# A change to a kernel

A Trainium2 kernel in Tile. Each change is traced through the code before it is run; then its result is given, and at the end why.

## The inputs

From the reference program:

~~~python
D_MODEL = 1024
BATCH = 1
SEQ = 512
DEPTH = 2
CHUNK = 64
EPS = 1e-6
HEAD_DIM = 64
ATTN_WIDTH = D_MODEL // 2
ATTN_HEADS = ATTN_WIDTH // HEAD_DIM
ROPE_DIM = HEAD_DIM // 4
ROPE_THETA = 500000.0
IDX_HEADS = 4
IDX_DIM = 64
IDX_SCALE = (IDX_DIM ** -0.5) * (IDX_HEADS ** -0.5)
TOPK_MAX = 256
QBLOCK = 64
CONV_WIDTH = D_MODEL // 2
CONV_GROUPS = 8
CONV_K = 3
N_BRANCH = 2
MLP_HIDDEN = 4 * D_MODEL
PROJ_SIZES = (ATTN_WIDTH, ATTN_WIDTH, ATTN_WIDTH, IDX_HEADS * IDX_DIM, IDX_DIM, IDX_HEADS,
              CONV_WIDTH, CONV_WIDTH, CONV_WIDTH, N_BRANCH * D_MODEL)
IN_COLS = sum(PROJ_SIZES)
DEPTH_2 = 1
ATTN_WIDTH_2 = D_MODEL // 2
ATTN_HEAD_DIM = 64
N_ATTN_HEADS = ATTN_WIDTH_2 // ATTN_HEAD_DIM
MLSTM_WIDTH = D_MODEL - ATTN_WIDTH_2
N_MLSTM_HEADS = 4
MLSTM_HEAD_DIM = MLSTM_WIDTH // N_MLSTM_HEADS
MLSTM_CHUNK = 64
CONV_WIDTH_2 = 4
DILATED_PATTERNS = ((128, 1), (512, 4), (2048, 16))
ATTN_BLOCK = 128
ATTN_SCALE = ATTN_HEAD_DIM ** -0.5
N_MOD = 6
def setup_inputs(seed=0):
    out = dict(first_inputs(seed))
    for name, value in second_inputs(seed + 1).items():
        if name != "x":
            out[name + "_2"] = value
    return out
def setup_inputs(seed=0):
    import zlib
    import numpy as np
    out = dict(_drawn_inputs(seed))
    spreads = {}
    factors = {'g_mix_2': 5.21,
     'b_conv_2': 64.0,
     'b_igate_2': 64.0,
     'q_norm_g_2': 8.0,
     'k_norm_g_2': 8.0,
     'mlstm_norm_g_2': 22.047,
     'g_ffn_2': 11.193}
    for name, (base, spread) in spreads.items():
        noise = np.random.default_rng([zlib.crc32(name.encode()), seed]).standard_normal(out[name].shape)
        drawn = base * np.exp(spread * noise) if base else spread * noise
        out[name] = __import__('jax').numpy.asarray(drawn.astype(out[name].dtype))
    for name, factor in factors.items():
        out[name] = (out[name] * factor).astype(out[name].dtype)
    return out
~~~

## The kernel

This version passes the check below. Parts that the changes do not touch are left out, as marked.

~~~python
import math
from collections import deque
from contextlib import ExitStack
import concourse.bass as bass
import concourse.tile as tile
from concourse import mybir
from concourse._compat import with_exitstack
F32 = mybir.dt.float32
F32R = mybir.dt.float32r
AF = mybir.ActivationFunctionType
ALU = mybir.AluOpType
PSUM = bass.MemoryType.PSUM
P = 128
T = 512
D = 1024
NT = T // P
KT = D // P
EPS = 1e-6
NEG = -1.0e30
INADM = -3.0e38
TAKEN = -3.3e38
TAKEN_CUT = -3.2e38
FF2 = 2816
C_NMIX, C_NMLP, C_NFIN, C_GMIX, C_GFFN = 0, 16, 32, 40, 48
# ... lines 25 to 27 left out
C_QG, C_KG = 120, 121
C_MG = 122
C_BADA = 126
C_GB = 174
C_C = 175
NCOLS = 183
K_ID, K_ONE, K_M0, K_RC, K_RS = 0, 128, 256, 384, 896
K_RES = 1408
K_DB = 1408
K_TRI, K_TRM, K_S32, K_O32 = 1920, 2048, 2176, 2208
K_SQ, K_SN = 2432, 2944
NCONST = 3456
class Prog:
    def __init__(self, split, ahead):
        self.items = []
        self.split = split
        self.ahead = ahead
    def run(self):
# ... lines 46 to 51 left out
        for kind, pay in self.items:
            if kind == "unit":
                while nxt < len(units) and nxt <= cur + self.ahead:
                    self.split(units[nxt])
                    nxt += 1
                cur += 1
                credit += rate
                while credit >= 1.0:
                    credit -= 1.0
                    if bg:
# ... lines 62 to 68 left out
            elif kind == "drain":
                while bg:
                    bg.popleft()()
def interleave(a, b):
# ... lines 73 to 75 left out
    for i, x in enumerate(a):
        out.extend(x)
        while j < nb and (j + 1) * na <= (i + 1) * nb:
            out.extend(b[j])
            j += 1
    while j < nb:
        out.extend(b[j])
        j += 1
    return out
@with_exitstack
def blocks_kernel(ctx: ExitStack, tc: tile.TileContext, a: dict, out: bass.AP, stop=None):
    nc = tc.nc
    dve, act, pe = nc.vector, nc.scalar, nc.tensor
    cp = ctx.enter_context(tc.tile_pool(name="cp", bufs=1))
    xp = ctx.enter_context(tc.tile_pool(name="xp", bufs=1))
    gp = ctx.enter_context(tc.tile_pool(name="gp", bufs=60))
    bp = ctx.enter_context(tc.tile_pool(name="bp", bufs=1))
    rawp = ctx.enter_context(tc.tile_pool(name="rawp", bufs=3))
    whp = ctx.enter_context(tc.tile_pool(name="whp", bufs=4))
    sp = ctx.enter_context(tc.tile_pool(name="sp", bufs=4))
    mmp = ctx.enter_context(tc.tile_pool(name="mmp", bufs=4, space=PSUM))
    atp = ctx.enter_context(tc.tile_pool(name="atp", bufs=3, space=PSUM))
    otp = ctx.enter_context(tc.tile_pool(name="otp", bufs=1, space=PSUM))
    uid = [0]
    def nm(s):
        uid[0] += 1
        return f"{s}_{uid[0]}"
    def slot(dt=F32, w=T):
        return gp.tile([P, w], dt, tag="g", name=nm("g"))
    def mmbank():
        return mmp.tile([P, T], F32, tag="mm", name=nm("mm"))
    def atbank():
        return atp.tile([P, T], F32, tag="at", name=nm("at"))
    def small(w, tag):
        return sp.tile([P, w], F32, tag=tag, name=nm(tag))
    cols = cp.tile([P, NCOLS], F32, name="cols")
    kon = cp.tile([P, K_RES], F32, name="kon")
    epsc = cp.tile([P, 1], F32, name="epsc")
    modc = cp.tile([P, 48], F32, name="modc")
    dve.memset(epsc, EPS)
    ident = kon[:, K_ID : K_ID + P]
    ones = kon[:, K_ONE : K_ONE + P]
    mask0 = kon[:, K_M0 : K_M0 + P]
    def col(c):
        return cols[:, c : c + 1]
    x = [xp.tile([P, T], F32, name=f"x{j}") for j in range(KT)]
    raws = {}
    def fetch(chunk):
        W, r0, kt, c0, cw = chunk
        raw = rawp.tile([P, kt, cw], F32, tag="raw", name=nm("raw"))
        nc.sync.dma_start(raw, W[r0 : r0 + kt * P, c0 : c0 + cw].rearrange("(k p) c -> p k c", p=P))
        return raw
    def split(u):
        chunk, k0, kn, cc0, ccn = u["src"]
        if id(chunk) not in raws:
            raws[id(chunk)] = fetch(chunk)
        raw = raws[id(chunk)][:, k0 : k0 + kn, cc0 : cc0 + ccn]
        hi = whp.tile([P, kn, ccn], F32R, tag="wh", name=nm("wh"))
        lo = whp.tile([P, kn, ccn], F32R, tag="wl", name=nm("wl"))
        act.copy(hi, raw)
        dve.tensor_sub(lo, raw, hi.bitcast(F32))
        u["hi"], u["lo"] = hi, lo
    prog = Prog(split, 2)
    I = prog.items
    def chunk(W, r0, kt, c0, cw):
        return [W, r0, kt, c0, cw]
    def halves(ch):
        us = []
        for c in range(0, ch[4], 256):
            us.append({"src": (ch, 0, ch[2], c, min(256, ch[4] - c))})
        return us
    def linear(W, row0, kts, c0, widths, xs, evac, parts_=1):
        pieces = []
        bank = {}
        total = sum(kts)
        cw = sum(widths)
        TW = T // parts_
        steps = []
        kbase = 0
        for kt in kts:
            ch = chunk(W, row0 + kbase * P, kt, c0, cw)
            us = halves(ch)
            steps.append((kbase, kt, us))
            kbase += kt
        for part in range(parts_):
            cs = slice(part * TW, (part + 1) * TW)
            for kbase, kt, us in steps:
                for u in us:
                    u0, un = u["src"][3], u["src"][4]
                    first = part == 0
                    off = 0
                    for j, w in enumerate(widths):
                        o = off - u0
                        off += w
                        if not 0 <= o < un:
                            continue
                        def emit(u=u, j=j, o=o, w=w, kb=kbase, kt=kt, cs=cs):
                            if kb == 0:
                                bank[j] = mmbank()
                            ps = bank[j][:w, :TW]
                            for k in range(kt):
                                hi, lo = xs(kb + k)
                                wh = u["hi"][:, k, o : o + w]
                                wl = u["lo"][:, k, o : o + w]
                                st = kb + k == 0
                                en = kb + k == total - 1
                                pe.matmul(ps, wh, hi[:, cs], start=st, stop=False)
                                pe.matmul(ps, wh, lo[:, cs], start=False, stop=False)
                                pe.matmul(ps, wl, hi[:, cs], start=False, stop=en)
                            if kb + kt == total:
                                evac(j, bank.pop(j)[:, :TW], cs)
                        pieces.append(([("unit", u)] if first else []) + [("do", emit)])
                        first = False
        return pieces
    def linear_tok(W, c0, xs, evac):
        pieces = []
        bank = {}
        for s in range(2):
            ch = chunk(W, s * 4 * P, 4, c0, 512)
            for h in range(2):
                u = {"src": (ch, 2 * h, 2, 0, 512)}
                for i in range(NT):
                    def emit(u=u, i=i, kb=4 * s + 2 * h):
                        if kb == 0:
                            bank[i] = mmbank()
                        ps = bank[i]
                        for k in range(2):
                            hi, lo = xs(kb + k)
                            xh = hi[:, i * P : (i + 1) * P]
                            xl = lo[:, i * P : (i + 1) * P]
                            wh = u["hi"][:, k, :]
                            wl = u["lo"][:, k, :]
                            pe.matmul(ps, xh, wh, start=kb + k == 0, stop=False)
                            pe.matmul(ps, xl, wh, start=False, stop=False)
                            pe.matmul(ps, xh, wl, start=False, stop=kb + k == KT - 1)
                        if kb + 2 == KT:
                            evac(i, bank.pop(i), slice(0, T))
                    pieces.append(([("unit", u)] if i == 0 else []) + [("do", emit)])
        return pieces
    def add(pieces):
        for p in pieces:
            I.extend(p)
    def do(f):
        I.append(("do", f))
    def flat(pieces):
        return [it for p in pieces for it in p]
    S = {}
    def hilo(src):
        hi = slot(F32R)
        lo = slot(F32R)
        act.copy(hi, src)
        dve.tensor_sub(lo, src, hi.bitcast(F32))
        return hi, lo
    def prep(key, j, gcol):
        hi = slot(F32R)
        lo = slot(F32R)
        act.activation(hi, x[j], AF.Copy, scale=gcol)
        dve.scalar_tensor_tensor(lo, x[j], gcol, hi.bitcast(F32), op0=ALU.mult, op1=ALU.subtract)
        S[key, j] = (hi, lo)
        square(key, j)
    def square(key, j, scale=1.0, cs=slice(0, T)):
        if j == 0:
            if (key, "ss") not in S:
                S[key, "ss"] = slot()
            act.activation(S[key, "ss"][:, cs], x[j][:, cs], AF.Square, scale=scale)
        else:
            sq = slot()
            act.activation(sq[:, cs], x[j][:, cs], AF.Square, scale=scale)
            dve.tensor_add(S[key, "ss"][:, cs], S[key, "ss"][:, cs], sq[:, cs])
    def rstd(key):
        ps = atbank()
        pe.matmul(ps, ones, S[key, "ss"], start=True, stop=True)
        sd = slot()
        act.activation(sd, ps, AF.Sqrt, bias=epsc, scale=1.0 / D)
        rs = slot()
        dve.reciprocal(rs, sd)
        S[key, "rs"] = rs
    SWAP = [(i + 8) % 16 if i < 16 else i for i in range(32)]
    def rope(ps, rows, outs):
        sh = slot()
        t = slot()
        dve.stream_shuffle(sh[:rows], ps[:rows], SWAP)
        dve.tensor_mul(t[:rows], ps[:rows], S["Cr"][:rows])
        dve.tensor_mul(sh[:rows], sh[:rows], S["Sr"][:rows])
        for o in outs:
            dve.tensor_add(o, t[:rows], sh[:rows])
    def attn_unit(pair, i, stacks, V, bias, O):
        st = {}
        W = (i + 1) * P
        def scores():
            qs, ql, ks = stacks[pair]
            WM = max(W, 2 * P)
            for hh in range(2):
                r = slice(64 * hh, 64 * hh + 64)
                ps = atbank()
                pe.matmul(ps[:, :WM], qs[hh][:, i * P : (i + 1) * P], ks[hh][:, :WM], start=True, stop=False)
                pe.matmul(ps[:, :WM], ql[r, i * P : (i + 1) * P], ks[hh][r, :WM], start=False, stop=True)
                s = slot()
                nmax = small(1, "nm")
                dve.tensor_tensor_reduce(
                    s[:, :W], ps[:, :W], bias(i), scale=-0.125, scalar=3.0e38,
                    op0=ALU.add, op1=ALU.min, accum_out=nmax,
                )
                den = small(1, "den")
                S["exp"] = act.activation(s[:, :W], s[:, :W], AF.Exp, bias=nmax, scale=-1.0, accum_out=den)
                rec = small(1, "rec")
                dve.reciprocal(rec, den)
                act.activation(s[:, :W], s[:, :W], AF.Copy, scale=rec)
                st[hh] = s
        def transp():
            for hh in range(2):
                ps = atbank()
                s = st.pop(hh)
                for j in range(i + 1):
                    pe.transpose(ps[:, j * P : (j + 1) * P], s[:, j * P : (j + 1) * P], ident)
                pt = slot()
                if hh == 0:
                    dve.tensor_copy(pt[:, :W], ps[:, :W])
                else:
                    act.copy(pt[:, :W], ps[:, :W])
                st["T", hh] = pt
        def product():
            if i == 0:
                S["ops"] = otp.tile([P, T], F32, tag="ot", name=nm("ot"))
            ops = S["ops"]
            for j in range(i + 1):
                for hh in range(2):
                    h = 2 * pair + hh
                    pe.matmul(
                        ops[64 * hh : 64 * hh + 64, i * P : (i + 1) * P],
                        V(j)[:, 64 * h : 64 * h + 64],
                        st["T", hh][:, j * P : (j + 1) * P],
                        start=j == 0,
                        stop=j == i,
                    )
            st.pop(("T", 0))
            st.pop(("T", 1))
            if i == NT - 1:
                O[pair] = hilo(ops)
                stacks.pop(pair)
        return scores, transp, product
    def parts(q32, k32):
        qs = [slot(F32R), slot(F32R)]
        ks = [slot(F32R), slot(F32R)]
        ql = slot(F32R)
        for hh in range(2):
            r = slice(64 * hh, 64 * hh + 64)
            o = slice(64 - 64 * hh, 128 - 64 * hh)
            act.copy(ks[hh][r], k32[r])
            act.copy(qs[hh][r], q32[r])
            dve.tensor_sub(ks[hh][o], k32[r], ks[hh][r].bitcast(F32))
            act.copy(qs[hh][o], q32[r])
            dve.tensor_sub(ql[r], q32[r], qs[hh][r].bitcast(F32))
        return qs, ql, ks
    def attn_pieces(q, k, V, bias, O):
        stacks = {}
        def stack(pair):
            def f():
                stacks[pair] = parts(q.pop(pair), k.pop(pair))
            return ("do", f)
        us = [attn_unit(a_, i, stacks, V, bias, O) for a_ in range(4) for i in range(NT)]
        n = len(us)
        pieces = []
        I.append(stack(0))
        for t in range(n + 2):
            p = []
            if t < n and t % NT == 1 and t // NT < 3:
                p.append(stack(t // NT + 1))
            if t < n:
                p.append(("do", us[t][0]))
            if 1 <= t <= n:
                p.append(("do", us[t - 1][1]))
            if t >= 2:
                p.append(("do", us[t - 2][2]))
            for it in p:
                pieces.append([it])
        return pieces
    def dma_in():
        nc.sync.dma_start(cols, a["cols"])
        for j in range(4):
            nc.sync.dma_start(x[j], a["xT"][j * P : (j + 1) * P, :])
        raws[id(first_chunk[0])] = fetch(first_chunk[0])
        for j in range(4, KT):
            nc.sync.dma_start(x[j], a["xT"][j * P : (j + 1) * P, :])
        nc.sync.dma_start(kon, a["const"][:, :K_RES])
        for j in range(KT):
            prep("n", j, col(C_NMIX + j))
    first_chunk = []
    def sqrt_table():
        with tc.issue_after(S["act"].ins):
            act.activation(small(1, "nm"), epsc, AF.Sqrt)
    def layer1(l, nextprep):
        W = a["w_in"][l]
        key = ("mix", l)
        def xs(k):
            return S["n", k]
        iq = {}
        iwc = {}
        def evA(j, ps, cs):
            if j < 2:
                t = slot()
                rope(ps, P, [t])
                ql = slot(F32R)
                for hh in range(2):
                    qs = slot(F32R)
                    r = slice(64 * hh, 64 * hh + 64)
                    o = slice(64 - 64 * hh, 128 - 64 * hh)
                    act.copy(qs[r], t[r])
                    act.copy(qs[o], t[r])
                    dve.tensor_sub(ql[r], t[r], qs[r].bitcast(F32))
                    iq[2 * j + hh] = (qs, ql)
            else:
                t = slot()
                rope(ps, 64, [t[0:64, :]])
                for hh in range(2):
                    ks = slot(F32R)
                    r = slice(64 * hh, 64 * hh + 64)
                    o = slice(64 - 64 * hh, 128 - 64 * hh)
                    act.copy(ks[r], t[0:64])
                    iq["k", hh] = ks
                    dve.tensor_sub(ks[o], t[0:64], iq["k", 0][0:64].bitcast(F32))
                iw = slot()
                dve.tensor_mul(iw[0:4, :], ps[64:68, :], S["n", "rs"][64:68, :])
                iq["w"] = iw
        def norm():
            rstd("n")
            rs = S["n", "rs"]
            Cr, Sr, rs2 = slot(), slot(), slot()
            dve.tensor_mul(Cr, kon[:, K_RC : K_RC + T], rs)
            dve.tensor_mul(Sr, kon[:, K_RS : K_RS + T], rs)
            S["Cr"], S["Sr"] = Cr, Sr
        def norm2():
            rs = S["n", "rs"]
            rs2 = slot()
            dve.tensor_mul(rs2, rs, rs)
            S["rs2"] = rs2
            rcol = small(NT, "rcol")
            for i in range(NT):
                junk = small(P, "junk")
                dve.scalar_tensor_tensor(
                    junk, rs[:, i * P : (i + 1) * P], 1.0, ident,
                    op0=ALU.mult, op1=ALU.mult, accum_out=rcol[:, i : i + 1],
                )
            S["rcol"] = rcol
        gA = linear(W, 0, [4, 4], 1536, [P, P, 68], xs, evA)
        if l == 0:
            first_chunk.append(gA[0][0][1]["src"][0])
            do(dma_in)
        add(gA[:3])
        do(norm)
        add(gA[3:])
        do(norm2)
        q, k, V = {}, {}, {}
        def evq(j, ps, cs):
            q[j] = slot()
            rope(ps, P, [q[j]])
        def evk(j, ps, cs):
            k[j] = slot()
            rope(ps, P, [k[j]])
        acc = {}
        biasr = {}
        def iwcols():
            ps = atbank()
            for i in range(NT):
                pe.transpose(ps[:, 4 * i : 4 * i + 4], iq["w"][0:4, i * P : (i + 1) * P], ident[0:4, 0:4])
            c = small(4 * NT, "iwc")
            act.activation(c, ps[:, : 4 * NT], AF.Copy, scale=1.0 / 16.0)
            iwc[0] = c
            iq.pop("w")
        def iscore(i, h):
            def f():
                W_ = (i + 1) * P
                r = slice(64 * (h % 2), 64 * (h % 2) + 64)
                ps = atbank()
                qs, ql = iq[h]
                ks = iq["k", h % 2]
                pe.matmul(ps[:, :W_], qs[:, i * P : (i + 1) * P], ks[:, :W_], start=True, stop=False)
                pe.matmul(ps[:, :W_], ql[r, i * P : (i + 1) * P], ks[r, :W_], start=False, stop=True)
                wc = iwc[0][:, 4 * i + h : 4 * i + h + 1]
                if h == 0:
                    acc[i] = slot()
                    dve.tensor_scalar(acc[i][:, :W_], ps[:, :W_], 0.0, wc, op0=ALU.max, op1=ALU.mult)
                else:
                    t = slot()
                    act.activation(t[:, :W_], ps[:, :W_], AF.Relu)
                    dve.scalar_tensor_tensor(acc[i][:, :W_], t[:, :W_], wc, acc[i][:, :W_], op0=ALU.mult, op1=ALU.add)
                if h == 3:
                    dve.memset(acc[i][0:64, W_ - 64 : W_], INADM)
                if h == 3 and i == NT - 1:
                    iq.clear()
            return f
        def topk(i, r):
            def f():
                W_ = (i + 1) * P
                m8 = small(8, "m8")
                dve.max(m8, acc[i][:, :W_])
                dve.match_replace(acc[i][:, :W_], m8, acc[i][:, :W_], TAKEN)
                if r == 15:
                    if i == 1:
                        biasr[0] = bp.tile([P, 1152], F32, tag="bias", name=nm("bias"))
                    o = {1: 0, 2: 256, 3: 640}[i]
                    dve.tensor_scalar(biasr[0][:, o : o + W_], acc.pop(i)[:, :W_], TAKEN_CUT, NEG, op0=ALU.is_gt, op1=ALU.mult)
                    biasr[i] = biasr[0][:, o : o + W_]
            return f
        gq = linear(W, 0, [4, 4], 0, [P] * 4, xs, evq)
        gk = linear(W, 0, [4, 4], 512, [P] * 4, xs, evk)
        add(gq[:2])
        do(iwcols)
        I.append(("rate", 2.0))
        I.append(("bg", [iscore(i, h) for i in (1, 2, 3) for h in range(4)]))
        I.append(("bg", [topk(i, r) for i in (1, 2, 3) for r in range(16)]))
        add(gq[2:])
        add(gk)
        def evv(i, ps, cs):
            V[i] = slot()
            act.activation(V[i], ps, AF.Copy, scale=S["rcol"][:, i : i + 1])
        add(linear_tok(W, 1024, xs, evv))
        cc, cv, ycv = {}, {}, {}
        def evC(j, ps, cs):
            cc[j] = slot()
            act.copy(cc[j], ps)
        def evH(j, ps, cs):
            t = cc.pop(j)
            dve.tensor_mul(t, ps, t)
            dve.tensor_mul(t, t, S["rs2"])
            y = slot()
            w = [col(C_CW1 + 12 * l + 4 * n + j) for n in range(3)]
            act.activation(y, t, AF.Copy, scale=w[2])
            dve.scalar_tensor_tensor(y[:, 1:], t[:, : T - 1], w[1], y[:, 1:], op0=ALU.mult, op1=ALU.add)
            dve.scalar_tensor_tensor(y[:, 2:], t[:, : T - 2], w[0], y[:, 2:], op0=ALU.mult, op1=ALU.add)
            cv[j] = y
        def evB(j, ps, cs):
            t = cv.pop(j)
            dve.tensor_mul(t, ps, t)
            dve.tensor_mul(t, t, S["n", "rs"])
            ycv[j] = hilo(t)
        add(linear(W, 0, [4, 4], 2372, [P] * 4, xs, evC))
        add(linear(W, 0, [4, 4], 2884, [P] * 4, xs, evH))
        add(linear(W, 0, [4, 4], 1860, [P] * 4, xs, evB))
        g1, g0 = {}, {}
        def evg1(g):
            def f(j, ps, cs):
                t = slot()
                dve.tensor_mul(t, ps, S["n", "rs"])
                act.activation(t, t, AF.Sigmoid)
                g1[4 * g + j] = t
            return f
        def evyc(g):
            def f(j, ps, cs):
                t = g1[4 * g + j]
                dve.tensor_mul(t, ps, t)
            return f
        def evg0(g):
            def f(j, ps, cs):
                t = slot()
                dve.tensor_mul(t, ps, S["n", "rs"])
                g0[4 * g + j] = t
            return f
        for g in range(2):
            add(linear(W, 0, [4, 4], 4420 + 512 * g, [P] * 4, xs, evg1(g)))
        for g in range(2):
            add(linear(a["w_conv_out"][l], 0, [4], 512 * g, [P] * 4, lambda k: ycv[k], evyc(g)))
        I.append(("drain", None))
        do(ycv.clear)
        O = {}
        def bias(i):
            return mask0 if i == 0 else biasr[i]
        g0p = []
        for g in range(2):
            g0p += linear(W, 0, [4, 4], 3396 + 512 * g, [P] * 4, xs, evg0(g))
        at = attn_pieces(q, k, lambda j: V[j], bias, O)
        I.extend(interleave(at, g0p))
        def sig0():
            with tc.issue_after(S["exp"].ins):
                for j in range(KT):
                    act.activation(g0[j], g0[j], AF.Sigmoid)
            for d in (q, k, V, biasr):
                d.clear()
            for j in range(KT):
                S.pop(("n", j))
        do(sig0)
        m = {}
        def evao(g):
            def f(j, ps, cs):
                j = 4 * g + j
                t = g0.pop(j)
                dve.tensor_mul(t, ps, t)
                dve.tensor_add(t, t, g1.pop(j))
                m[j] = hilo(t)
            return f
        for g in range(2):
            add(linear(a["w_attn_out"][l], 0, [4], 512 * g, [P] * 4, lambda k: O[k], evao(g)))
        do(O.clear)
        def evmix(g):
            def f(j, ps, cs):
                j = 4 * g + j
                dve.tensor_add(x[j], ps, x[j])
                prep("n", j, col(C_NMLP + 8 * l + j))
            return f
        for g in range(2):
            add(linear(a["w_mix_out"][l], 0, [4, 4], 512 * g, [P] * 4, lambda k: m[k], evmix(g)))
        do(m.clear)
        hid = {}
        def evup(c, g):
            def f(j, ps, cs):
                r = slot()
                dve.scalar_tensor_tensor(r, ps, 0.0, S["n", "rs"], op0=ALU.max, op1=ALU.mult)
                S["act"] = act.activation(r, r, AF.Square)
                hid[c, 4 * g + j] = hilo(r)
            return f
        def evdn(c, g):
            def f(j, ps, cs):
                j = 4 * g + j
                dve.tensor_add(x[j][:, cs], ps, x[j][:, cs])
                if c == 3:
                    nextprep(j, cs)
            return f
        def up(c):
            p = []
            for g in range(2):
                p += linear(a["w_mlp_up"][l], 0, [4, 4], 1024 * c + 512 * g, [P] * 4, xs, evup(c, g))
            return p
        def down(c):
            p = []
            for g in range(2):
                p += linear(a["w_mlp_down"][l], 1024 * c, [4, 4], 512 * g, [P] * 4, lambda k: hid[c, k], evdn(c, g),
                            parts_=2 if l == 1 and c == 3 and g == 1 else 1)
            def free():
                for k in range(KT):
                    hid.pop((c, k))
            p.append([("do", free)])
            return p
        def freen():
            for j in range(KT):
                S.pop(("n", j))
        u0 = up(0)
        add(u0[:2])
        do(lambda: rstd("n"))
        if l == 1:
            do(ada_start)
            I.append(("rate", 0.8))
            I.append(("bg", [ada(n) for n in range(48)] + [ada_end]))
        add(u0[2:])
        add(up(1))
        add(down(0))
        add(up(2))
        add(down(1))
        add(up(3))
        do(freen)
        add(down(2))
        I.append(("drain", None))
        if l == 1:
            do(sqrt_table)
        add(down(3))
    modp = cp.tile([P, 2, 48], F32, name="modp")
    def ada_start():
        for n in range(2):
            cb = slot()
            nc.gpsimd.dma_start(cb, a["cb"][:, T * n : T * (n + 1)])
            act.activation(cb, cb, AF.Silu)
            S["cb", n] = cb
    def ada(n):
        def f():
            for n2 in range(2):
                w = slot()
                nc.gpsimd.dma_start(w, a["w_ada"][n * P : (n + 1) * P, T * n2 : T * (n2 + 1)])
                dve.scalar_tensor_tensor(
                    w, w, 1.0, S["cb", n2], op0=ALU.mult, op1=ALU.mult, accum_out=modp[:, n2, n : n + 1]
                )
        return f
    gm = cp.tile([P, KT], F32, name="gm")
    gf = cp.tile([P, KT], F32, name="gf")
    def ada_end():
        S.pop(("cb", 0))
        S.pop(("cb", 1))
        dve.tensor_add(modc, modp[:, 0, :], modp[:, 1, :])
        dve.tensor_add(modc, modc, cols[:, C_BADA : C_BADA + 48])
        dve.scalar_tensor_tensor(gm, modc[:, 8:16], 1.0, cols[:, C_GMIX : C_GMIX + 8], op0=ALU.add, op1=ALU.mult)
        dve.tensor_mul(gm, gm, cols[:, C_NFIN : C_NFIN + 8])
        dve.scalar_tensor_tensor(gf, modc[:, 32:40], 1.0, cols[:, C_GFFN : C_GFFN + 8], op0=ALU.add, op1=ALU.mult)
    SH_M, GT_M, SH_F, GT_F = 0, 16, 24, 40
    def colsum(keys, cs):
        ps = atbank()
        i0, n = cs.start // P, (cs.stop - cs.start) // P
        for m, key in enumerate(keys):
            for i in range(n):
                c = n * m + i
                pe.matmul(ps[:, c : c + 1], S[key, "ss"][:, (i0 + i) * P : (i0 + i + 1) * P], ones[:, 0:1], start=True, stop=True)
            if cs.stop == T:
                S.pop((key, "ss"))
        return ps, n
    def spread(c, n):
        d = slot()
        for i in range(n):
            dve.tensor_scalar(d[:, i * P : (i + 1) * P], ident, c[:, i : i + 1], None, op0=ALU.mult)
        ps = atbank()
        pe.matmul(ps[:, : n * P], ones, d[:, : n * P], start=True, stop=True)
        return ps[:, : n * P]
    def hnorm(key, bank, g, sh, cs, js=range(KT)):
        js = list(js)
        ts = {}
        def scaled(j):
            t = ts[j] = slot()
            dve.scalar_tensor_tensor(t[:, cs], x[j][:, cs], g[:, j : j + 1], bank, op0=ALU.mult, op1=ALU.mult)
# ... lines 680 to 691 left out
    def norm_parts(bank, g, sh, cs):
        if cs.start == 0:
            hnorm("h", bank, g, sh, cs, range(4))
            S["rest"] = lambda: hnorm("h", bank, g, sh, cs, range(4, KT))
        else:
            S.pop("rest")()
            hnorm("h", bank, g, sh, cs)
    def fin_sq(j, cs):
        square("f1", j, cs=cs)
        square("f2", j, scale=col(C_NFIN + j), cs=cs)
        if j == KT - 1 and cs.start == 0:
            fin(slice(0, T // 2))
    def fin(cs):
        ps, n = colsum(["f1", "f2"], cs)
        v, r12 = small(NT, "n4"), small(NT, "n4")
        r1 = small(NT, "n4")
        dve.tensor_scalar(v[:, :n], ps[:, 0:n], EPS / D, EPS * EPS, op0=ALU.mult, op1=ALU.add)
        dve.scalar_tensor_tensor(v[:, :n], ps[:, n : 2 * n], 1.0 / D, v[:, :n], op0=ALU.mult, op1=ALU.add)
        act.activation(r12[:, :n], v[:, :n], AF.Sqrt)
        dve.reciprocal(r12[:, :n], r12[:, :n])
        act.activation(r1[:, :n], ps[:, 0:n], AF.Sqrt, bias=epsc, scale=1.0 / D)
        norm_parts(spread(r12, n), gm, SH_M, cs)
        S["r1", cs.start] = r1
    def fin_x(cs):
        n = (cs.stop - cs.start) // P
        r1 = S.pop(("r1", cs.start))
        dve.reciprocal(r1[:, :n], r1[:, :n])
        b1 = spread(r1, n)
        for j in range(KT):
            dve.scalar_tensor_tensor(x[j][:, cs], x[j][:, cs], col(C_NFIN + j), b1, op0=ALU.mult, op1=ALU.mult)
    def ffn_norm(cs):
        ps, n = colsum(["n2"], cs)
        r = small(NT, "n4")
        act.activation(r[:, :n], ps[:, 0:n], AF.Sqrt, bias=epsc, scale=1.0 / D)
        dve.reciprocal(r[:, :n], r[:, :n])
        norm_parts(spread(r, n), gf, SH_F, cs)
    def block2():
        W = a["w_in_2"]
        def xs(k):
            return S["h", k]
        C2 = {}
        def consts2():
            for n, (o, w) in {"db": (K_DB, T), "misc": (K_TRI, 2 * P + 64), "sq": (K_SQ, T), "sn": (K_SN, T)}.items():
                C2[n] = slot()
                nc.gpsimd.dma_start(C2[n][:, :w], a["const"][:, o : o + w])
            for n in ("sq", "sn"):
                r = slot(F32R)
                act.copy(r, C2[n])
                C2[n] = r
            C2["tri"] = C2["misc"][:, 0:P]
            C2["trm"] = C2["misc"][:, P : 2 * P]
            C2["s32"] = C2["misc"][:, 2 * P : 2 * P + 32]
            C2["o32"] = C2["misc"][:, 2 * P + 32 : 2 * P + 64]
        q, k, V, sq = {}, {}, {}, {}
        def evqk(d):
            def f(j, ps, cs):
                if cs.start == 0:
                    d[j], sq[j] = slot(), slot()
                act.copy(d[j][:, cs], ps)
                act.activation(sq[j][:, cs], ps, AF.Square)
            return f
        def select(ps, sel, t):
            pe.matmul(ps, sel, t[0], start=True, stop=False)
            pe.matmul(ps, sel, t[1], start=False, stop=True)
        def qk1(nm_):
            def f():
                ps = atbank()
                for j in range(4):
                    pe.matmul(ps[32 * j : 32 * j + 32, :], C2["s32"], sq.pop(j), start=True, stop=True, tile_position=(0, 32 * j))
                t = slot()
                act.activation(t, ps, AF.Sqrt, bias=epsc, scale=1.0 / 64)
                dve.reciprocal(t, t)
                S[nm_] = hilo(t)
            return f
        def qk2(nm_, d, gc):
            def f():
                t = S.pop(nm_)
                for j in range(4):
                    ps = atbank()
                    select(ps, C2["sq"][:, P * j : P * (j + 1)], t)
                    dve.scalar_tensor_tensor(d[j], d[j], col(gc), ps, op0=ALU.mult, op1=ALU.mult)
            return f
        do(consts2)
        ga = linear(W, 0, [4, 4], 0, [P] * 4, xs, evqk(q), parts_=2)
        do(lambda: fin(slice(T // 2, T)))
        add(ga)
        do(lambda: fin_x(slice(0, T // 2)))
        do(lambda: fin_x(slice(T // 2, T)))
        gk = linear(W, 0, [4, 4], 512, [P] * 4, xs, evqk(k))
        add(gk[:2])
        do(qk1("rq"))
# ... lines 783 to 785 left out
        def evv(d):
            def f(i, ps, cs):
                d[i] = slot()
                act.copy(d[i], ps)
            return f
        gv = linear_tok(W, 1024, xs, evv(V))
        add(gv[:2])
        do(qk1("rk"))
# ... lines 794 to 796 left out
        G = {}
        def evG(j, ps, cs):
            t = slot()
            act.activation(t[:8, :], ps[:8, :], AF.Identity, bias=cols[:8, C_GB : C_GB + 1])
            G["r"] = t
        add(linear(W, 0, [4, 4], 3584, [8], xs, evG))
        def gates1():
            ps = atbank()
# ... lines 805 to 807 left out
            gt = bp.tile([P, NT, 8], F32, tag="gt", name="gt")
            dve.tensor_copy(gt, ps[:, : 8 * NT].rearrange("p (i g) -> p i g", g=8))
            z = gt[:, :, 4:8]
            u = bp.tile([P, NT, 4], F32, tag="gu", name="gu")
            v = bp.tile([P, NT, 4], F32, tag="gv", name="gv")
            w = bp.tile([P, NT, 4], F32, tag="gw", name="gw")
            lf = bp.tile([P, NT, 4], F32, tag="lf", name="lf")
# ... lines 815 to 827 left out
        def gates2():
# ... lines 829 to 832 left out
            bt = bp.tile([P, 2, NT, 4], F32, tag="bt", name="bt")
            dve.tensor_copy(bt.rearrange("p n i h -> p (n i h)"), ps[:, 0:32])
            ab = bp.tile([P, NT, NT, 4], F32, tag="ab", name="ab")
# ... lines 836 to 848 left out
        def gates3():
# ... lines 850 to 859 left out
            N = slot()
# ... lines 861 to 871 left out
        def evconv(d, base):
            def f(j, ps, cs):
                c = slot()
                act.copy(c, ps)
                y = slot()
                w = [col(C_CW2 + 8 * n + base + j) for n in range(4)]
                act.activation(y, c, AF.Identity, scale=w[3], bias=col(C_CB2 + base + j))
                for n in range(3):
                    s = 3 - n
                    dve.scalar_tensor_tensor(y[:, s:], c[:, : T - s], w[n], y[:, s:], op0=ALU.mult, op1=ALU.add)
                d[j] = y
            return f
        def evog(j, ps, cs):
            og[j] = slot()
            act.copy(og[j], ps)
        O = {}
        db = lambda i: C2["db"][:, (3 - i) * P : T]
        pieces = linear(W, 0, [4, 4], 1536, [P] * 4, xs, evconv(qm, 0))
        pieces[2] = pieces[2] + [("do", gates1)]
        pieces[6] = pieces[6] + [("do", gates2)]
        pk = linear(W, 0, [4, 4], 2048, [P] * 4, xs, evconv(km, 4))
        pk[4] = pk[4] + [("do", gates3)]
        pieces += pk
        pieces += linear_tok(W, 2560, xs, evv(vm))
        I.extend(interleave(attn_pieces(q, k, lambda j: V[j], db, O), pieces))
        def post_attn():
            for d in (q, k, V):
                d.clear()
            with tc.issue_after(S["exp"].ins):
                for j in range(4):
                    for d in (qm, km):
                        act.activation(d[j], d[j], AF.Silu)
            C2.pop("db")
            C2.pop("sq")
        do(post_attn)
        M = {}
        PT = {}
        num = {}
        def place(h, j):
            if j == 0:
                PT[h, 0] = slot()
            elif j == 1:
                t = slot()
                PT[h, 1] = t[:, 0:384]
                PT[h, 3] = t[:, 384:512]
            elif j == 2:
                if h % 2 == 0:
                    M["half"] = slot()
                PT[h, 2] = M["half"][:, 256 * (h % 2) : 256 * (h % 2) + 256]
        def decay(h):
            def f():
                nb = atbank()
                select(nb, C2["sn"][:, P * h : P * (h + 1)], G["N"])
                for j in range(NT):
                    place(h, j)
                dg = slot()
                for j in range(NT):
                    dve.tensor_add(dg[:, j * P : (j + 1) * P], nb[:, j * P : (j + 1) * P], C2["trm"])
                for j in range(NT):
                    for i in range(j, NT):
                        src = dg if i == j else nb
                        act.activation(
                            PT[h, j][:, (i - j) * P : (i - j + 1) * P], src[:, i * P : (i + 1) * P],
                            AF.Exp, scale=-1.0, bias=G["ab"][:, j, i, h : h + 1],
                        )
            return f
        def sprod(h, j):
            def f():
                ps = atbank()
                w = T - j * P
                pe.matmul(ps[:, :w], km[h][:, j * P : (j + 1) * P], qm[h][:, j * P :], start=True, stop=True)
                dve.scalar_tensor_tensor(PT[h, j], ps[:, :w], 128.0 ** -0.5, PT[h, j], op0=ALU.mult, op1=ALU.mult)
            return f
        def nprod(h):
            def f():
                ps = atbank()
                for j in range(NT):
                    pe.matmul(ps[:, j * P :], vm[j][:, P * h : P * (h + 1)], PT[h, j], start=j == 0, stop=j == NT - 1)
                num[h] = slot()
                act.copy(num[h], ps)
                num["s", h] = slot()
                act.activation(num["s", h], ps, AF.Square)
            return f
# ... lines 955 to 969 left out
        def mtail2():
            ss = atbank()
            for h in range(4):
                pe.matmul(ss[32 * h : 32 * h + 32, :], C2["o32"], num.pop(("s", h)), start=True, stop=True, tile_position=(0, 32 * h))
            t = G.pop("den")
            dve.scalar_tensor_tensor(t, ss, 1.0 / 128.0, t, op0=ALU.mult, op1=ALU.add)
            act.activation(t, t, AF.Sqrt)
            dve.reciprocal(t, t)
            G["f"] = hilo(t)
            with tc.issue_after(S["exp"].ins):
                for h in range(4):
                    act.activation(og[h], og[h], AF.Sigmoid)
        hm = {}
        def mtail3():
            for h in range(4):
                ps = atbank()
                select(ps, C2["sn"][:, P * h : P * (h + 1)], G["f"])
                t = num.pop(h)
                dve.scalar_tensor_tensor(t, t, col(C_MG + h), ps, op0=ALU.mult, op1=ALU.mult)
                dve.tensor_mul(t, t, og.pop(h))
                hm[h] = hilo(t)
            G.clear()
            C2.clear()
        core = []
        for h in range(4):
            core.append([("do", decay(h))])
        for h in range(4):
            for j in range(NT):
                core.append([("do", sprod(h, j))])
        for h in range(4):
            core.append([("do", nprod(h))])
        core.append([("do", mtail1)])
        I.extend(interleave(core, linear(W, 0, [4, 4], 3072, [P] * 4, xs, evog)))
        def after_proj():
            for j in range(KT):
                S.pop(("h", j))
            for d in (qm, km, vm):
                d.clear()
        do(after_proj)
        do(mtail2)
        def evout(g):
            def f(j, ps, cs):
                j = 4 * g + j
                dve.scalar_tensor_tensor(x[j][:, cs], ps, modc[:, GT_M + j : GT_M + j + 1], x[j][:, cs], op0=ALU.mult, op1=ALU.add)
                square("n2", j, cs=cs)
                if j == KT - 1 and cs.start == 0 and cs.stop < T:
                    ffn_norm(cs)
            return f
        def mx(k_):
            return O[k_] if k_ < 4 else hm[k_ - 4]
        for g in range(2):
            p = linear(a["w_out_2"], 0, [4, 4], 512 * g, [P] * 4, mx, evout(g), parts_=1 + g)
            if g == 0:
                p[2] = p[2] + [("do", mtail3)]
# ... lines 1024 to 1028 left out
        def gateup(c, g):
            c0 = (8 * c + 2 * g) * P
            chg = chunk(a["w_gate_2"], 0, 8, c0, 256)
            chu = chunk(a["w_up_2"], 0, 8, c0, 256)
            us = {(w, s): {"src": (ch, 4 * s, 4, 0, 256)} for s in range(2) for w, ch in (("g", chg), ("u", chu))}
            nparts = 2 if c == 0 and g == 0 else 1
            TW = T // nparts
            bank = {}
            pieces = []
            for part in range(nparts):
                cs = slice(part * TW, (part + 1) * TW)
                for s in range(2):
                    for wch in ("g", "u"):
                        u = us[wch, s]
                        for j in range(2):
                            def emit(u=u, s=s, wch=wch, j=j, cs=cs):
# ... lines 1045 to 1057 left out
                                if wch == "g":
                                    t = bank["s", j] = slot()
                                    act.activation(t[:, cs], ps, AF.Silu)
                                else:
                                    t = bank.pop(("s", j))
                                    dve.tensor_mul(t[:, cs], ps, t[:, cs])
# ... lines 1064 to 1067 left out
                                    dve.tensor_sub(lo[:, cs], t[:, cs], hi[:, cs].bitcast(F32))
                            pieces.append(([("unit", u)] if j == 0 and part == 0 else []) + [("do", emit)])
            return pieces
        def up(c):
            p = []
            for g in range(4 if c < 2 else 3):
                p += gateup(c, g)
            return p
        def evff(c, g):
            def f(j, ps, cs):
                j = 4 * g + j
                dve.scalar_tensor_tensor(x[j], ps, modc[:, GT_F + j : GT_F + j + 1], x[j], op0=ALU.mult, op1=ALU.add)
                if c == 2:
                    nc.sync.dma_start(out[j * P : (j + 1) * P, :], x[j])
            return f
        def down(c):
            p = []
            kts = [4, 4] if c < 2 else [4, 2]
            for g in range(2):
                p += linear(a["w_down_2"], 1024 * c, kts, 512 * g, [P] * 4, lambda k_: ff[c, k_], evff(c, g))
            def free():
                for k_ in range(sum(kts)):
                    ff.pop((c, k_))
            p.append([("do", free)])
            return p
        add(up(0))
# ... lines 1094 to 1098 left out
    def debug_out():
        for j in range(KT):
            nc.sync.dma_start(out[j * P : (j + 1) * P, :], x[j])
    def prep_next(l):
        return lambda j, cs: prep("n", j, col(C_NMIX + 8 * l + j))
    if stop == "l0":
        layer1(0, lambda j, cs: None)
# ... lines 1106 to 1108 left out
    layer1(0, prep_next(1))
    layer1(1, fin_sq if stop is None else (lambda j, cs: None))
    if stop == "l1":
        do(debug_out)
# ... lines 1113 to 1116 left out
_OUT = (D, T)
def _pack(inputs):
    import numpy as np
    f = {k: np.asarray(v) for k, v in inputs.items()}
    def cl(v):
        return np.ascontiguousarray(v.reshape(-1, P).T)
    parts = [cl(f["norm_mix"]), cl(f["norm_mlp"]), cl(f["norm_final"]), cl(f["g_mix_2"]), cl(f["g_ffn_2"]),
             cl(f["conv_w"]), cl(f["w_conv_2"]), cl(f["b_conv_2"]),
             cl(np.tile(f["q_norm_g_2"].reshape(-1), 2)), cl(np.tile(f["k_norm_g_2"].reshape(-1), 2)),
# ... lines 1126 to 1129 left out
    parts += [gb, cl(f["c_2"])]
    cols = np.concatenate(parts, axis=1)
    assert cols.shape[1] == NCOLS, cols.shape
    K = np.zeros((P, NCONST), np.float32)
    p = np.arange(P)
# ... lines 1135 to 1140 left out
    C = np.ones((P, T), np.float32)
# ... lines 1142 to 1162 left out
    A = {
        "xT": np.ascontiguousarray(f["x"][0].T),
        "cols": cols,
        "const": K,
        "cb": np.ascontiguousarray(np.broadcast_to(f["c_2"].reshape(1, D), (P, D))),
        "w_ada": np.ascontiguousarray(f["w_ada_2"][0].T),
# ... lines 1169 to 1174 left out
def kernel(**inputs):
# ... lines 1176 to 1182 left out
    args = {n: nc.dram_tensor(n, v.shape, _mybir.dt.from_np(v.dtype), kind="ExternalInput").ap() for n, v in arrays.items()}
    o = nc.dram_tensor("out_0_dram", _OUT, _mybir.dt.float32, kind="ExternalOutput").ap()
# ... lines 1185 to 1189 left out
~~~

## The check

Each version is built for the chip and then run in the instruction-level simulator with its race detector on. The run must end, and the outputs must be finite and agree with the reference within bounds. A version can fail by a data race, a semaphore race, a deadlock, NaN or inf, wrong values, a read of memory that it has not written, or a refusal by the build. The simulator fills memory that was never written with NaN and refuses most reads of bytes that still belong to an earlier tile. Tile gives a tile its slot at its first write; tiles of one tag take their slots in the order in which the code first writes them, while other ready work may be reordered; a deadlock over slots is found when the kernel is built.

## Change 1, to the kernel above

~~~diff
--- before.py
+++ after.py
@@ -350,17 +350,23 @@
             for it in p:
                 pieces.append([it])
         return pieces
-    def dma_in():
-        nc.sync.dma_start(cols, a["cols"])
-        for j in range(4):
-            nc.sync.dma_start(x[j], a["xT"][j * P : (j + 1) * P, :])
-        raws[id(first_chunk[0])] = fetch(first_chunk[0])
-        for j in range(4, KT):
-            nc.sync.dma_start(x[j], a["xT"][j * P : (j + 1) * P, :])
-        nc.sync.dma_start(kon, a["const"][:, :K_RES])
-        for j in range(KT):
-            prep("n", j, col(C_NMIX + j))
-    first_chunk = []
+    START = [1, 1, 2, 4]
+    def dma_in(chunks):
+        def f():
+            nc.sync.dma_start(cols, a["cols"])
+            j = 0
+            for ch in chunks:
+                for _ in range(ch[2]):
+                    nc.scalar.dma_start(x[j], a["xT"][j * P : (j + 1) * P, :])
+                    j += 1
+                raws[id(ch)] = fetch(ch)
+            while j < KT:
+                nc.scalar.dma_start(x[j], a["xT"][j * P : (j + 1) * P, :])
+                j += 1
+            nc.scalar.dma_start(kon, a["const"][:, :K_RES])
+            for j in range(KT):
+                prep("n", j, col(C_NMIX + j))
+        return f
     def sqrt_table():
         with tc.issue_after(S["act"].ins):
             act.activation(small(1, "nm"), epsc, AF.Sqrt)
@@ -417,13 +423,12 @@
                     op0=ALU.mult, op1=ALU.mult, accum_out=rcol[:, i : i + 1],
                 )
             S["rcol"] = rcol
-        gA = linear(W, 0, [4, 4], 1536, [P, P, 68], xs, evA)
+        gA = linear(W, 0, [4, 4] if l else START, 1536, [P, P, 68], xs, evA)
         if l == 0:
-            first_chunk.append(gA[0][0][1]["src"][0])
-            do(dma_in)
-        add(gA[:3])
+            do(dma_in([gA[3 * n][0][1]["src"][0] for n in range(3)]))
+        add(gA[:-3])
         do(norm)
-        add(gA[3:])
+        add(gA[-3:])
         do(norm2)
         q, k, V = {}, {}, {}
         def evq(j, ps, cs):
~~~

### Trace

1. The hunks in order.
 - Hunk 1 replaces `dma_in` and `first_chunk` with `START = [1, 1, 2, 4]` and a factory `dma_in(chunks)`. Its inner `f` loads `cols` on sync, `x[0..7]` and `kon` through `nc.scalar`, fetches three chunks (tag `raw`, 3 slots) on sync, then runs `prep` eight times (tag `g`).
 - Hunk 2 gives layer 0's `gA` the K split `START` (tags `raw`, `wh`, `wl`, `mm`), pre-fetches `gA[3 * n]` for n = 0, 1, 2, and moves the cut around `norm` from `[:3]`/`[3:]` to `[:-3]`/`[-3:]`.

2. Names and call form. `do(dma_in([...]))` passes the returned `f`, which runs later like any other "do" item. `START`, `fetch`, `raws` and `prep` are all bound in the enclosing function before `layer1` is called. The printed lines have no use of `first_chunk` beyond the removed ones.

3. Shape of `gA` for layer 0. `cw = 128 + 128 + 68 = 324`, and `sum(START) = 1+1+2+4 = 8 = KT`. `steps` gets kbase 0, 1, 2, 4. `halves` cuts at 0 and 256, so each step has two units, of widths 256 and 68.
 In unit 0, j=0 has o=0 and j=1 has o=128, while j=2 has o=256, which `if not 0 <= o < un` skips. In unit 1, j=0 gives o=-256 and j=1 gives o=-128, both skipped, and j=2 gives o=0. So a step yields three pieces: unit+do, do, unit+do. In total there are 12 pieces.

4. Do `gA[0]`, `gA[3]`, `gA[6]` begin with a unit item? `first` is set to `part == 0` at each unit, so the first piece of every step is `[("unit", u), ("do", emit)]`. `[0][1]["src"][0]` is therefore the chunk list of steps 0, 1 and 2, with kt 1, 1, 2. These are the very objects `split` looks up by `id(chunk)`, and the units keep them alive, so no id can be recycled.

5. `x` loads by hand. Chunk 0: `ch[2]` = 1, so x[0], j=1, then fetch. Chunk 1: x[1], j=2, fetch. Chunk 2: x[2], x[3], j=4, fetch. The `while` loads x[4] to x[7]. All eight tiles are written once, before `prep` is traced, and `cols` and `kon` are written too. A plain copy from the ACT queue is an ordinary hardware-generated DMA; the Trainium skill ties casts and accumulates to GpSimd, and here source and destination are both F32.

6. Two queues now write the inputs: can `prep` read `x[j]` before its DMA lands? Nothing relies on queue order. The reads `act.activation(hi, x[j], ...)` and `dve.scalar_tensor_tensor(lo, x[j], ...)` are tile reads after a tile write, so the framework inserts the completion wait for each, and likewise for `kon` and `cols`. Each `x[j]` has its own tile in `xp`, so no earlier tenant is involved. The ACT queue's DMA issues carry no wait on later work.

7. Raw slots. Three prefetches fill exactly `bufs=3`. Chunk 3 (kt 4) is fetched when unit 6 is split. Does it wait for something emitted later? Its slot belongs to chunk 0, whose readers are the `act.copy` and `tensor_sub` of units 0 and 1. `nxt <= cur + self.ahead` with ahead 2 splits unit 6 only around unit 4, after units 0 and 1 in order. The initial value of `cur` is in left-out lines of `run`, but splits go in unit order whatever it is, so units 0 and 1 always precede unit 6. The wait points backward and no cycle forms. The next chunk, that of `gq`, reuses chunk 1's slot after units 2 and 3 in the same way.
 Slot size: `[P,1,324]` is 1296 B and `[P,2,324]` is 2592 B per partition; both are under the 8192 B that `[P,4,512]` already requires. The pool does not grow.

8. `wh`/`wl` slots, four each. Splitting unit c+2 takes the slot of unit c-2. The matmuls on unit c-2 are emitted before unit c's item. First trip: units 0, 1, 2 occupy three slots. Middle: unit 5 reuses unit 1's slot, whose matmul readers are all in the j=2 emit of step 0. Last: unit 7 reuses unit 3's slot, read by step 1's j=2 piece. All these readers come earlier. Tiles are `[P,1,256]`, `[P,1,68]` up to `[P,4,256]`, within the existing size.

9. Operands of the kt = 1 case. `W[r0 : r0 + P, 1536:1860].rearrange("(k p) c -> p k c", p=P)` gives k=1; the tile is `[P,1,324]`. Row bases are 0, 128, 256 and 512 with 128, 128, 256 and 512 rows, covering 0..1023 once. `raws[...][:, 0:1, 0:256]` matches `hi` `[P,1,256]`; the second unit is `[:, 0:1, 256:324]` against `[P,1,68]`. The partition dimension leads every SBUF pattern.

10. Accumulation. In `emit`, `kb == 0` holds only in step 0, so each of the three banks is taken once; `mmp` has four. `st = kb + k == 0` is true for global k=0 only. `en` holds at kb=4, k=3, which is 7 = total-1. `kb + kt == total` holds only at 4+4=8, so `evac` runs once per j and pops its bank. The intermediate steps use `start=False` in the same bank.
 Could a second group's start clear the bits during the longer open period? The Trainium skill says a start clears the written-bits of its whole bank on the quadrants written, but the three j groups own separate `mm` tiles, and `rstd` writes an `at` bank. Two live tiles never share a bank. The k order, and so the arithmetic order, is that of the old [4, 4].

11. Placement of `norm`. `evA` reads `S["Cr"]`, `S["Sr"]` and `S["n", "rs"]`. For layer 0, `gA[:-3]` is nine pieces (kb 0, 1, 2), none of which evacuates; `norm` follows; `gA[-3:]` is kb=4 with the three evacuations. So the names exist before their first read. For layer 1 the list has six pieces, so `[:-3]` equals the old `[:3]` and the order is unchanged. `rstd` reads `ones` from `kon` and `S["n","ss"]`, both written in `f`.

12. Tag `g` order. Nothing in the nine pieces allocates a `g` slot, so the sequence of first writes (preps, squares, then `sd`, `rs`, `Cr`, `Sr`) is as before. Four more units pass through `run` before `("rate", 2.0)` and the first `bg` list, when the printed items have queued no background work yet; credit is spent whether or not `bg` holds anything. A small shift of leftover credit could at most move a background item by a unit, and the credit initialisation is in left-out lines. `drain` still precedes the attention that reads the bias.

13. Weighing. No fault was found. The riskiest new access is chunk 3's DMA into the `raw` slot of chunk 0 after three eager prefetches; in-order splitting through `self.split(units[nxt])` closes it, since units 0 and 1 are read out first. Second is `x` arriving on another queue, which the per-tile dependency covers. The forecast is that the build finishes and the outputs match the earlier version.

Verdict before the run: it passes the check (chance of passing: 94 in 100).

### Result

The version passed the check.

## Why change 1 passed

A near version read memory that it had not written, or went out of bounds:

~~~text
RuntimeError: Attempt to read data for sbuf tensor x4_94 (id: 14) accessed memory that's uninitialized
~~~

From that version to this one:

~~~diff
--- before.py
+++ after.py
@@ -361,4 +361,7 @@
                     j += 1
                 raws[id(ch)] = fetch(ch)
+            while j < KT:
+                nc.scalar.dma_start(x[j], a["xT"][j * P : (j + 1) * P, :])
+                j += 1
             nc.scalar.dma_start(kon, a["const"][:, :K_RES])
             for j in range(KT):
~~~

The place most easily broken was the load of `x[4]` to `x[7]`. `dma_in` receives only the first three chunks of `START = [1, 1, 2, 4]`, and `for _ in range(ch[2])` runs 1 + 1 + 2 = 4 times, so the loop over chunks stops at j = 4. The last four tiles are left to `while j < KT:`, which issues loads for j = 4, 5, 6, 7. The code itself decides this: `for j in range(KT): prep("n", j, col(C_NMIX + j))` reads all eight tiles.

The near version differs in those three lines alone. Its message names `x4_94`, the first tile that its loop over chunks never writes. The likely reader is `act.activation(hi, x[j], AF.Copy, scale=gcol)` or the `dve.scalar_tensor_tensor` beside it, since the message names no instruction. The earlier passing kernel had `for j in range(4, KT)` in that role.

The rest also holds. Each step gives three pieces, so `gA[3 * n]` starts a step. The three prefetches fit `bufs=3`. Evacuation happens only at `kb + kt == total`, in the last three pieces, after `norm`.

On a chip. No chip run of this version is shown, and a pass in the simulator leaves that open.

The trace in hindsight. Step 5 decided it: it counted j up to 4 over the three chunks and gave x[4] to x[7] to the `while`, exactly the lines the near version lacks. Steps 7 and 12 touch the left-out start values in `run`; step 7 needs only the printed order of `split(units[nxt])`, while step 12 leaves the leftover credit open. The pass settles for the simulator that this shift does no harm and that the two input queues are ordered for the reads. Step 13 ranked the reuse of chunk 0's `raw` slot as riskiest, whereas the near version broke at the load coverage that step 5 had closed.

To carry over. When a fixed load loop is rewritten to follow a list of chunks, add up what the listed chunks cover and check that the remaining tiles are loaded before a loop reads all of them.
